# A change to a kernel

A Trainium2 kernel in Tile for eight cores. Each change is traced through the code before it is run; then its result is given, and at the end why.

## The reference

~~~python
import math
import jax, jax.numpy as jnp
from jax import lax
import numpy as np
D_MODEL = 1024
BATCH = 1
SEQ = 1024
DEPTH = 1
PLE_DIM = 256
N_DIFF_HEADS = 8
DIFF_HEAD_DIM = 64
DIFF_V_DIM = 2 * DIFF_HEAD_DIM
N_RET_HEADS = 4
RET_KEY_DIM = 128
RET_VAL_DIM = 2 * RET_KEY_DIM
D_FF = 4 * D_MODEL
Q_BLOCK = 128
RET_CHUNK = 128
EPS = 1e-6
DIFF_QK_W = N_DIFF_HEADS * 2 * DIFF_HEAD_DIM
DIFF_V_W = N_DIFF_HEADS * DIFF_V_DIM
RET_QK_W = N_RET_HEADS * RET_KEY_DIM
RET_V_W = N_RET_HEADS * RET_VAL_DIM
IN_SPLITS = (DIFF_QK_W, DIFF_QK_W, DIFF_V_W,
             RET_QK_W, RET_QK_W, RET_V_W, RET_V_W,
             D_MODEL, D_MODEL)
D_IN = sum(IN_SPLITS)
kernel_name = "hybrid_diffattn_retention_gated_block"
def rms_norm(x, g):
    xf = x.astype(jnp.float32)
    y = xf * lax.rsqrt(jnp.mean(xf * xf, axis=-1, keepdims=True) + EPS)
    return (y * g.astype(jnp.float32)).astype(x.dtype)
def alibi_slopes(n_heads):
    return 2.0 ** (-8.0 * jnp.arange(1, n_heads + 1, dtype=jnp.float32) / n_heads)
def diff_attention(q, k, v, lam):
    B, S, H, _, d = q.shape
    e = v.shape[-1]
    n_blocks = S // Q_BLOCK
    scale = d ** -0.5
    kpos = jnp.arange(S)
    slopes = alibi_slopes(H)[:, None, None, None]
    def block(i):
        start = i * Q_BLOCK
        qb = lax.dynamic_slice_in_dim(q, start, Q_BLOCK, axis=1)
        s = jnp.einsum('bqhcd,bkhcd->bhcqk', qb, k).astype(jnp.float32) * scale
        qpos = start + jnp.arange(Q_BLOCK)
        dist = (qpos[:, None] - kpos[None, :]).astype(jnp.float32)
        logits = jnp.where(dist >= 0, s - slopes * dist, -jnp.inf)
        probs = jax.nn.softmax(logits, axis=-1)
        a = probs[:, :, 0] - lam * probs[:, :, 1]
        return jnp.einsum('bhqk,bkhe->bqhe', a.astype(v.dtype), v)
    out = lax.map(block, jnp.arange(n_blocks))
    return out.transpose(1, 0, 2, 3, 4).reshape(B, S, H, e)
def retention(q, k, v):
    B, S, H, dk = q.shape
    dv = v.shape[-1]
    C = RET_CHUNK
    n_chunks = S // C
    dt = q.dtype
    log_gamma = jnp.log(1.0 - 2.0 ** (-5.0 - jnp.arange(H, dtype=jnp.float32)))
    pos = jnp.arange(C, dtype=jnp.float32)
    rel = pos[:, None] - pos[None, :]
    decay_intra = jnp.where(rel >= 0, jnp.exp(log_gamma[:, None, None] * rel), 0.0).astype(dt)
    q_decay = jnp.exp(log_gamma[None, :] * (pos[:, None] + 1.0)).astype(dt)
    k_decay = jnp.exp(log_gamma[:, None] * (C - 1.0 - pos[None, :])).astype(dt)
    chunk_decay = jnp.exp(log_gamma * C).astype(dt)
    k = k * (dk ** -0.5)
    to_chunks = lambda t: t.reshape(B, n_chunks, C, H, t.shape[-1]).transpose(1, 0, 2, 3, 4)
    qc, kc, vc = to_chunks(q), to_chunks(k), to_chunks(v)
    def step(R, inp):
        qi, ki, vi = inp
        s = jnp.einsum('bnhk,bmhk->bhnm', qi, ki) * decay_intra
        intra = jnp.einsum('bhnm,bmhv->bnhv', s, vi)
        cross = jnp.einsum('bnhk,bhkv->bnhv', qi, R) * q_decay[None, :, :, None]
        R_new = R * chunk_decay[None, :, None, None] + jnp.einsum('bmhk,bmhv,hm->bhkv', ki, vi, k_decay)
        return R_new, intra + cross
    R0 = jnp.zeros((B, H, dk, dv), dt)
    _, out = lax.scan(step, R0, (qc, kc, vc))
    return out.transpose(1, 0, 2, 3, 4).reshape(B, S, H, dv)
def setup_float32(seed: int = 0) -> dict:
    key = jax.random.key(0)
    ks = jax.random.split(key, 24)
    f32 = jnp.float32
    nrm = lambda k, shape, s: (jax.random.normal(k, shape, f32) * s)
    gain = lambda k, shape: 1.0 + 0.02 * jax.random.normal(k, shape, f32)
    L = DEPTH
    return {
        "x": nrm(ks[0], (BATCH, SEQ, D_MODEL), 1.0),
        "p": nrm(ks[1], (DEPTH, BATCH, SEQ, PLE_DIM), 1.0),
        "g_mix": gain(ks[2], (L, D_MODEL)),
        "w_in": nrm(ks[3], (L, D_MODEL, D_IN), D_MODEL ** -0.5),
        "lam_q1": nrm(ks[4], (L, DIFF_HEAD_DIM), 0.1),
        "lam_k1": nrm(ks[5], (L, DIFF_HEAD_DIM), 0.1),
        "lam_q2": nrm(ks[6], (L, DIFF_HEAD_DIM), 0.1),
        "lam_k2": nrm(ks[7], (L, DIFF_HEAD_DIM), 0.1),
        "g_diff_sub": gain(ks[8], (L, DIFF_V_DIM)),
        "g_ret_sub": gain(ks[9], (L, N_RET_HEADS, RET_VAL_DIM)),
        "w_branch_diff": nrm(ks[10], (L, DIFF_V_W, D_MODEL), DIFF_V_W ** -0.5),
        "w_branch_ret": nrm(ks[11], (L, RET_V_W, D_MODEL), RET_V_W ** -0.5),
        "w_out": nrm(ks[12], (L, D_MODEL, D_MODEL), D_MODEL ** -0.5),
        "g_mlp": gain(ks[13], (L, D_MODEL)),
        "w_ff1": nrm(ks[14], (L, D_MODEL, D_FF), D_MODEL ** -0.5),
        "w_ff2": nrm(ks[15], (L, D_FF, D_MODEL), D_FF ** -0.5),
        "g_ple": gain(ks[16], (L, D_MODEL)),
        "w_ple_gate": nrm(ks[17], (L, D_MODEL, D_MODEL), D_MODEL ** -0.5),
        "w_ple": nrm(ks[18], (L, PLE_DIM, D_MODEL), PLE_DIM ** -0.5),
        "g_final": gain(ks[19], (D_MODEL,)),
    }
def reference_float32(x, p, g_mix, w_in, lam_q1, lam_k1, lam_q2, lam_k2, g_diff_sub, g_ret_sub,
              w_branch_diff, w_branch_ret, w_out, g_mlp, w_ff1, w_ff2, g_ple, w_ple_gate,
              w_ple, g_final):
    B, S, _ = x.shape
    split_idx = list(np.cumsum(IN_SPLITS)[:-1])
    for i in range(DEPTH):
        h = rms_norm(x, g_mix[i])
        proj = h @ w_in[i]
        qa, ka, va, qr, kr, vr, gr, gate_a, gate_r = jnp.split(proj, split_idx, axis=-1)
        lam_init = 0.8 - 0.6 * math.exp(-0.3 * i)
        lam = (jnp.exp(jnp.sum(lam_q1[i] * lam_k1[i]).astype(jnp.float32))
               - jnp.exp(jnp.sum(lam_q2[i] * lam_k2[i]).astype(jnp.float32)) + lam_init)
        qa = qa.reshape(B, S, N_DIFF_HEADS, 2, DIFF_HEAD_DIM)
        ka = ka.reshape(B, S, N_DIFF_HEADS, 2, DIFF_HEAD_DIM)
        va = va.reshape(B, S, N_DIFF_HEADS, DIFF_V_DIM)
        ya = diff_attention(qa, ka, va, lam)
        ya = (rms_norm(ya, g_diff_sub[i]) * (1.0 - lam_init)).reshape(B, S, DIFF_V_W)
        qr = qr.reshape(B, S, N_RET_HEADS, RET_KEY_DIM)
        kr = kr.reshape(B, S, N_RET_HEADS, RET_KEY_DIM)
        vr = vr.reshape(B, S, N_RET_HEADS, RET_VAL_DIM)
        yr = rms_norm(retention(qr, kr, vr), g_ret_sub[i]).reshape(B, S, RET_V_W)
        yr = jax.nn.silu(gr) * yr
        mixed = (jax.nn.sigmoid(gate_a) * (ya @ w_branch_diff[i])
                 + jax.nn.sigmoid(gate_r) * (yr @ w_branch_ret[i]))
        x = x + mixed @ w_out[i]
        h2 = rms_norm(x, g_mlp[i])
        x = x + jnp.square(jax.nn.relu(h2 @ w_ff1[i])) @ w_ff2[i]
        gate_p = jax.nn.sigmoid(rms_norm(x, g_ple[i]) @ w_ple_gate[i])
        x = x + gate_p * (p[i] @ w_ple[i])
    return rms_norm(x, g_final)
_drawn_inputs = setup_float32
def setup_float32(seed=0):
    import zlib
    import numpy as np
    out = dict(_drawn_inputs(seed))
    spreads = {}
    factors = {'g_mix': 2.93,
     'lam_k1': 4.391,
     'lam_q2': 4.605,
     'g_diff_sub': 178.721,
     'g_ret_sub': 75.953,
     'g_mlp': 10.022,
     'g_ple': 200.0,
     'g_final': 22.994,
     'p': 8.0,
     'w_ple_gate': 8.0,
     'w_ple': 8.0}
    for name, (base, spread) in spreads.items():
        noise = np.random.default_rng([zlib.crc32(name.encode()), seed]).standard_normal(out[name].shape)
        drawn = base * np.exp(spread * noise) if base else spread * noise
        out[name] = __import__('jax').numpy.asarray(drawn.astype(out[name].dtype))
    for name, factor in factors.items():
        out[name] = (out[name] * factor).astype(out[name].dtype)
    return out
def setup_inputs():
    return {k: jnp.asarray(v).astype(jnp.bfloat16) for k, v in setup_float32(0).items()}
def reference(**inputs):
    out = reference_float32(**{k: v.astype(jnp.float32) for k, v in inputs.items()})
    return jax.tree.map(lambda v: v.astype(jnp.bfloat16), out)
~~~

## The kernel

This version passes the check below.

~~~python
import numpy as np
from contextlib import ExitStack
import concourse.bass as bass
import concourse.tile as tile
from concourse import mybir
from concourse.libnrt import PhysicalAddress, get_dma_mask_from_physical, logical_to_physical_core_id
F32 = mybir.dt.float32
F16 = mybir.dt.float16
BF16 = mybir.dt.bfloat16
ACT = mybir.ActivationFunctionType
ALU = mybir.AluOpType
GROUPS = [list(range(8))]
EPS = 1e-6
P = 128
NT = 8
def input_shard_spec():
    return {}
def _tables():
    f = np.float64
    ident = np.eye(P, dtype=np.float16)
    q = np.arange(P)[:, None].astype(f)
    u = np.arange(1024)[None, :].astype(f)
    bias = np.zeros((8, P, 1024), np.float16)
    for h in range(8):
        slope = 2.0 ** (-(h + 1))
        dist = q + 896 - u
        bias[h] = np.where(dist >= 0, -slope * dist, -60000.0).astype(np.float16)
    m = np.arange(P).astype(f)
    dm = np.zeros((8, P, P), np.float16)
    cst = np.zeros((8, P, 2), np.float32)
    qd = np.zeros((8, P, P), np.float32)
    for c in range(8):
        g = np.log(1.0 - 2.0 ** (-5.0 - (c // 2)))
        dm[c] = np.where(m[None, :] >= m[:, None], np.exp(-g * (m[:, None] + 1)), 0.0)
        cst[c, :, 0] = np.exp(g * (P - 1 - m))
        cst[c, :, 1] = np.exp(g * P)
        qd[c] = np.exp(g * (m + 1))[None, :]
    return ident, bias, dm, cst, qd
def kernel(tc, ins, outs):
    nc = tc.nc
    out = outs[0]
    ident_np, bias_np, dm_np, cst_np, qd_np = _tables()
    ident_d = nc.inline_tensor(ident_np, name="ident_tab")
    bias_d = nc.inline_tensor(bias_np, name="bias_tab")
    dm_d = nc.inline_tensor(dm_np, name="dm_tab")
    cst_d = nc.inline_tensor(cst_np, name="cst_tab")
    qd_d = nc.inline_tensor(qd_np, name="qd_tab")
    pid = nc.sync.partition_id()
    w_in = ins["w_in"]
    with ExitStack() as st:
        const = st.enter_context(tc.sbuf_pool(name="const", bufs=1))
        ring = st.enter_context(tc.sbuf_pool(name="ring", bufs=13))
        small = st.enter_context(tc.sbuf_pool(name="small", bufs=4))
        attn_stack = ExitStack()
        attn = attn_stack.enter_context(tc.sbuf_pool(name="attn", bufs=1))
        ps_stack = ExitStack()
        sps = ps_stack.enter_context(tc.psum_pool(name="sps", bufs=2))
        mm = ps_stack.enter_context(tc.psum_pool(name="mm", bufs=2))
        at = ps_stack.enter_context(tc.psum_pool(name="at", bufs=1))
        def slot(shape, dt=BF16):
            return ring.tile(shape, dt, name="w", tag="w")
        def load_cols(src):
            r = []
            for j in range(src.shape[1] // 512):
                t = slot([P, NT, 512])
                nc.sync.dma_start(out=t[:], in_=src[:, j * 512:(j + 1) * 512].rearrange("(k p) c -> p k c", p=P))
                r.append(t)
            return r
        def w_sec(dst, off):
            nc.sync.dma_start(
                out=dst, in_=w_in[0, :, bass.ds(off, P)].rearrange("(k p) c -> p k c", p=P)
            )
        head = pid // 2
        ident = const.tile([P, P], F16, name="ident")
        xs = [slot([P, 4, 1024]) for _ in range(2)]
        def load_x(t):
            nc.sync.dma_start(out=xs[t // 4][:, t % 4, :], in_=ins["x"][0, t * P:(t + 1) * P, :])
        load_x(0)
        load_x(1)
        grow = const.tile([40, P], BF16, name="grow")
        nc.sync.dma_start(out=ident[:], in_=ident_d[:, :])
        for j, n in enumerate(("g_mix", "g_mlp", "g_ple", "g_final", "g_ret_sub")):
            src = ins[n][:] if n == "g_final" else ins[n].rearrange("l h v -> (l h v)") if n == "g_ret_sub" else ins[n][0, :]
            nc.sync.dma_start(out=grow[j * 8:(j + 1) * 8, :], in_=src.rearrange("(k p) -> k p", p=P))
        load_x(2)
        load_x(3)
        wq = slot([P, NT, 384])
        w_sec(wq[:, :, 0:128], pid * 128)
        w_sec(wq[:, :, 128:256], pid * 128 + 1024)
        for t in range(4, 8):
            load_x(t)
        w_sec(wq[:, :, 256:384], pid * 128 + 2048)
        biasT = attn.tile([P, 1024], F16, name="biasT")
        nc.sync.dma_start(out=biasT[:], in_=bias_d[bass.ds(pid, 1), :, :].rearrange("o p f -> p (o f)"))
        lamt = const.tile([P, 4, 64], BF16, name="lamt")
        for j, n in enumerate(("lam_q1", "lam_k1", "lam_q2", "lam_k2")):
            nc.sync.dma_start(out=lamt[:, j, :], in_=ins[n][0, :].partition_broadcast(P))
        wr = slot([P, NT, 256])
        w_sec(wr[:, :, 0:128], head * 128 + 3072)
        w_sec(wr[:, :, 128:256], head * 128 + 3584)
        wv = slot([P, NT, 256])
        w_sec(wv[:, :, 0:128], pid * 128 + 4096)
        w_sec(wv[:, :, 128:256], pid * 128 + 5120)
        dmT = attn.tile([P, P], F16, name="dmT")
        nc.sync.dma_start(out=dmT[:], in_=dm_d[bass.ds(pid, 1), :, :].rearrange("o p f -> p (o f)"))
        qd = attn.tile([P, P], F32, name="qd")
        nc.sync.dma_start(out=qd[:], in_=qd_d[bass.ds(pid, 1), :, :].rearrange("o p f -> p (o f)"))
        cst = const.tile([P, 2], F32, name="cst")
        nc.sync.dma_start(out=cst[:], in_=cst_d[bass.ds(pid, 1), :, :].rearrange("o p f -> p (o f)"))
        kdec, cdec = cst[:, 0:1], cst[:, 1:2]
        gcol = const.tile([P, 1], BF16, name="gcol")
        nc.sync.dma_start(out=gcol[:], in_=ins["g_diff_sub"][0, :].rearrange("(p o) -> p o", o=1))
        hT = [ring.tile([P, NT, 512], F16, name="hT", tag="hT", bufs=2) for _ in range(2)]
        misc = slot([P, 4, 1024])
        xown, pown = misc[:, 2, :], misc[:, 3, 0:256]
        nc.sync.dma_start(out=xown, in_=ins["x"][0, bass.ds(pid * 128, 128), :])
        nc.sync.dma_start(out=pown, in_=ins["p"][0, 0, bass.ds(pid * 128, 128), :])
        wga = load_cols(w_in[0, :, 6144:7168])
        wgr = load_cols(w_in[0, :, 7168:8192])
        wpl = misc[:, 0:2, :]
        nc.sync.dma_start(out=wpl, in_=ins["w_ple"][0, :, :].rearrange("(k p) c -> p k c", p=P))
        wbr = load_cols(ins["w_branch_ret"][0, :, :])
        wbd = load_cols(ins["w_branch_diff"][0, :, :])
        wo = load_cols(ins["w_out"][0, :, :])
        wf1 = load_cols(ins["w_ff1"][0, :, :])
        wf2 = {}
        for b, fh in ((0, 0), (1, 0), (0, 1), (1, 1), (2, 0), (2, 1), (3, 0), (3, 1)):
            t = wf2[b, fh] = slot([P, 16, 256])
            nc.sync.dma_start(out=t[:], in_=ins["w_ff2"][0, fh * 2048:(fh + 1) * 2048, b * 256:(b + 1) * 256]
                              .rearrange("(k p) c -> p k c", p=P))
        wpg = load_cols(ins["w_ple_gate"][0, :, :])
        nc.scalar.preload_act_table_set("natural_log_exp_and_others")
        eps = const.tile([P, 3], F32, name="eps")
        for j, v in enumerate((EPS, EPS / 256, EPS / 65536)):
            nc.vector.memset(eps[:, j:j + 1], v)
        mhalf = const.tile([P, 1], F32, name="mhalf")
        nc.vector.memset(mhalf[:], -0.5)
        ones = const.tile([P, P], BF16, name="ones")
        nc.vector.memset(ones[:], 1.0)
        identb = const.tile([P, P], BF16, name="identb")
        nc.vector.tensor_copy(identb[:], ident[:])
        gc32 = const.tile([P, 1], F32, name="gc32")
        lprod = const.tile([P, 2, 64], F32, name="lprod")
        lsum = const.tile([P, 2], F32, name="lsum")
        lexp = const.tile([P, 2], F32, name="lexp")
        neglam = const.tile([P, 1], F32, name="neglam")
        gT = const.tile([P, 5, NT], F32, name="gT")
        pg = at.tile([P, 40], BF16, name="pg", tag="pa")
        nc.tensor.transpose(pg[:], grow[:], identb[0:40, 0:40])
        nc.vector.tensor_copy(gT[:], pg[:].rearrange("p (j k) -> p j k", k=NT))
        G_MLP, G_PLE, G_RET = 1.0 / 16, 1.0 / 256, 64.0
        nc.vector.tensor_scalar(gT[:, 1, :], gT[:, 1, :], G_MLP, None, ALU.mult)
        nc.vector.tensor_scalar(gT[:, 2, :], gT[:, 2, :], G_PLE, None, ALU.mult)
        X3 = 1.0 / 16
        nc.vector.tensor_scalar(gT[:, 4, :], gT[:, 4, :], G_RET, None, ALU.mult)
        def rstd_to(r, ss, n, scale=1.0):
            s2 = scale * scale
            nc.vector.tensor_scalar(r, ss, s2 / n, EPS * s2, ALU.mult, ALU.add)
            nc.gpsimd.tensor_tensor(r, r, mhalf[:, 0:r.shape[1]], ALU.pow)
        def rstd_wide(r, ss, n, j=0):
            nc.scalar.activation(r, ss, ACT.Ln, scale=(1.0, G_MLP ** 2, G_PLE ** 2)[j] / n, bias=eps[:, j:j + 1])
            nc.scalar.activation(r, r, ACT.Exp, scale=-0.5)
        def rstd_of(ss, n, name):
            r = small.tile([P, 1], F32, name=name)
            rstd_to(r[:], ss, n)
            return r
        qz = attn.tile([P, 2, 1024], F16, name="qz")
        nc.gpsimd.memset(qz[64:128, 0, :], 0.0)
        nc.gpsimd.memset(qz[0:64, 1, :], 0.0)
        kT = attn.tile([P, 1024], F16, name="kT")
        vv = attn.tile([P, NT, P], F16, name="vv")
        qrT = attn.tile([P, 1024], F16, name="qrT")
        krT = attn.tile([P, 1024], F16, name="krT")
        vr = attn.tile([P, NT, P], F16, name="vr")
        sil = attn.tile([P, 1024], F16, name="sil")
        def normed(xt, h):
            sq = attn.tile([P, 1024], BF16, name="sq", tag="sq", bufs=1)
            ss = small.tile([P, 1], F32, name="ss")
            nc.scalar.activation(sq[:], xt, ACT.Square, accum_out=ss[:])
            r = rstd_of(ss[:], 1024, "r")
            nc.vector.tensor_scalar(h, xt, r[:], None, ALU.mult)
        def h_pair():
            return attn.tile([P, 2, 1024], F16, name="h", tag="lg", bufs=3)
        def start(c):
            h2 = [h_pair() for _ in range(2)]
            hs = [h2[t // 2][:, t % 2, :] for t in range(4)]
            for t in range(4):
                normed(xs[c][:, t, :], hs[t])
            for k2 in range(4):
                pool, tag = ((mm, "mm"), (at, ("pa", "po")[k2 // 2]))[k2 % 2]
                pt = pool.tile([P, 2, 512], F16, name="pt", tag=tag)
                for k in range(2):
                    for t in range(4):
                        nc.tensor.transpose(pt[:, k, t * P:(t + 1) * P],
                                            hs[t][:, (k2 * 2 + k) * P:(k2 * 2 + k + 1) * P], ident[:])
                for k in range(2):
                    kk = k2 * 2 + k
                    if k2 % 2 == 0:
                        nc.vector.tensor_scalar(hT[c][:, kk, :], pt[:, k, :], gT[:, 0, kk:kk + 1], None, ALU.mult)
                    else:
                        nc.scalar.activation(hT[c][:, kk, :], pt[:, k, :], ACT.Copy, scale=gT[:, 0, kk:kk + 1])
        def projT(w, j, c):
            ps = mm.tile([P, 512], F32, name="ps", tag="mm")
            for k in range(NT):
                nc.tensor.matmul(ps[:], w[:, k, j * P:(j + 1) * P], hT[c][:, k, :],
                                 start=(k == 0), stop=(k == NT - 1))
            return ps
        def proj_attn(c):
            cs = slice(c * 512, (c + 1) * 512)
            ps = projT(wq, 0, c)
            nc.scalar.activation(qz[0:64, 0, cs], ps[0:64, :], ACT.Copy, scale=0.125)
            nc.vector.tensor_scalar(qz[64:128, 1, cs], ps[64:128, :], 0.125, None, ALU.mult)
            ps = projT(wq, 1, c)
            nc.scalar.copy(kT[:, cs], ps[:])
            ps = mm.tile([P, 4, P], F32, name="ps", tag="mm")
            for t in range(4):
                for k in range(NT):
                    nc.tensor.matmul(ps[:, t, :], hT[c][:, k, t * P:(t + 1) * P], wq[:, k, 256:384],
                                     start=(k == 0), stop=(k == NT - 1))
            nc.vector.tensor_copy(vv[:, c * 4:c * 4 + 4, :], ps[:])
        yaT = attn.tile([P, NT, P], F16, name="yaT")
        def att_scores(i):
            n = (i + 1) * P
            l2 = small.tile([P, 2], F32, name="l2")
            pexp = []
            for c in range(2):
                lg = attn.tile([P, 1024], F32, name="lg", tag="lg", bufs=3)
                last = 3.0e38
                for n0 in range(0, n, 512):
                    n1 = min(n, n0 + 512)
                    sc = sps.tile([P, 512], F32, name="sc", tag="sc")
                    nc.tensor.matmul(sc[:, :n1 - n0], qz[:, c, i * P:(i + 1) * P], kT[:, n0:n1], start=True, stop=True)
                    mx = small.tile([P, 1], F32, name="mx", bufs=6)
                    nc.vector.tensor_tensor_reduce(
                        out=lg[:, n0:n1], in0=sc[:, :n1 - n0], in1=biasT[:, 1024 - n + n0:1024 - n + n1], scale=-1.0,
                        scalar=last, op0=ALU.add, op1=ALU.min, accum_out=mx[:])
                    last = mx[:]
                pe = attn.tile([P, 1024], F16, name="pe", tag="pe", bufs=4)
                nc.scalar.activation(pe[:, :n], lg[:, :n], ACT.Exp, scale=-1.0, bias=mx[:], accum_out=l2[:, c:c + 1])
                pexp.append(pe)
            return pexp, l2
        def att_out(i, pexp, l2):
            n = (i + 1) * P
            rec = small.tile([P, 2], F32, name="rec")
            nc.vector.reciprocal(rec[:], l2[:])
            p0, p1 = pexp
            nc.vector.tensor_scalar(p0[:, :n], p0[:, :n], rec[:, 0:1], None, ALU.mult)
            nc.vector.tensor_scalar(p1[:, :n], p1[:, :n], rec[:, 1:2], neglam[:], ALU.mult, ALU.mult)
            nc.vector.tensor_tensor(p0[:, :n], p0[:, :n], p1[:, :n], ALU.add)
            aT = attn.tile([P, NT, P], F16, name="aT", tag="aT", bufs=2)
            pa = at.tile([P, NT, P], F16, name="pa", tag="pa")
            for k in range(i + 1):
                nc.tensor.transpose(pa[:, k, :], p0[:, k * P:(k + 1) * P], ident[:])
            nc.scalar.copy(aT[:, 0:i + 1, :], pa[:, 0:i + 1, :])
            po = at.tile([P, 2, P], F32, name="po", tag="po")
            for k in range(i + 1):
                nc.tensor.matmul(po[:, 0, :], vv[:, k, :], aT[:, k, :], start=(k == 0), stop=(k == i))
            sq2 = attn.tile([P, P], BF16, name="sq2", tag="sq2", bufs=2)
            nc.scalar.activation(sq2[:], po[:, 0, :], ACT.Square)
            nc.tensor.matmul(po[:, 1, :], ones[:], sq2[:], start=True, stop=True)
            rb = attn.tile([P, P], F32, name="rb", tag="rb", bufs=2)
            rstd_wide(rb[:], po[:, 1, :], 128)
            nc.vector.scalar_tensor_tensor(yaT[:, i, :], po[:, 0, :], gc32[:], rb[:], ALU.mult, ALU.mult)
        pend = []
        def attention(i):
            if i < NT:
                pend.append((i, *att_scores(i)))
            if i == NT or len(pend) > 1:
                att_out(*pend.pop(0))
        yrT = attn.tile([P, NT, P], F16, name="yrT")
        ssr = attn.tile([P, NT, P], F32, name="ssr")
        R = attn.tile([P, NT, P], F32, name="R")
        R16 = attn.tile([P, NT, P], F16, name="R16")
        def sigmoid(ps):
            e = attn.tile([P, 512], F32, name="e", tag="e", bufs=2)
            nc.scalar.activation(e[:], ps, ACT.Exp, scale=-1.0)
            nc.vector.tensor_scalar(e[:], e[:], 1.0e30, 1.0, ALU.min, ALU.add)
            nc.scalar.activation(e[:], e[:], ACT.Ln)
            return e
        def proj_ret(c):
            cs = slice(c * 512, (c + 1) * 512)
            ps = projT(wr, 0, c)
            nc.vector.tensor_tensor(qrT[:, cs].rearrange("p (j r) -> p j r", j=4), ps[:].rearrange("p (j r) -> p j r", j=4),
                                    qd[:].unsqueeze(1).broadcast_to([P, 4, P]), ALU.mult)
            ps = projT(wr, 1, c)
            nc.scalar.activation(krT[:, cs], ps[:], ACT.Copy, scale=float(128 ** -0.5))
            ps = mm.tile([P, 4, P], F32, name="ps", tag="mm")
            for t in range(4):
                for k in range(NT):
                    nc.tensor.matmul(ps[:, t, :], hT[c][:, k, t * P:(t + 1) * P], wv[:, k, 0:128],
                                     start=(k == 0), stop=(k == NT - 1))
            nc.scalar.copy(vr[:, c * 4:c * 4 + 4, :], ps[:])
            ps = projT(wv, 1, c)
            gr = attn.tile([P, 512], F16, name="gr", tag="gr", bufs=1)
            nc.vector.tensor_scalar(gr[:], ps[:], 1.0 / G_RET, None, ALU.mult)
            e = sigmoid(ps[:])
            nc.scalar.activation(e[:], e[:], ACT.Exp, scale=-1.0)
            nc.vector.tensor_tensor(sil[:, cs], gr[:], e[:], ALU.mult)
        def retention(c):
            ps = mm.tile([P, 4, P], F32, name="ps", tag="rt")
            pk = mm.tile([P, 4, P], F16, name="pk", tag="rt")
            for j in range(4):
                cs = slice((c * 4 + j) * P, (c * 4 + j + 1) * P)
                nc.tensor.matmul(ps[:, j, :], krT[:, cs], qrT[:, cs], start=True, stop=True)
            for j in range(4):
                cs = slice((c * 4 + j) * P, (c * 4 + j + 1) * P)
                nc.tensor.transpose(pk[:, j, :], krT[:, cs], ident[:])
            s16 = attn.tile([P, 4, P], F16, name="s16", tag="s16", bufs=2)
            nc.vector.tensor_tensor(s16[:], ps[:], dmT[:].unsqueeze(1).broadcast_to([P, 4, P]), ALU.mult)
            kd = attn.tile([P, 4, P], F16, name="kd", tag="kd", bufs=2)
            nc.scalar.activation(kd[:], pk[:], ACT.Copy, scale=kdec)
            pr = mm.tile([P, 4, P], F32, name="pr", tag="rt")
            for j in range(4):
                nc.tensor.matmul(pr[:, j, :], kd[:, j, :], vr[:, c * 4 + j, :], start=True, stop=True)
            for j in range(4):
                i = c * 4 + j
                if i == NT - 1:
                    break
                if i == 0:
                    nc.vector.tensor_copy(R[:, 1, :], pr[:, 0, :])
                else:
                    nc.vector.scalar_tensor_tensor(R[:, i + 1, :], R[:, i, :], cdec, pr[:, j, :], ALU.mult, ALU.add)
            rs = slice(c * 4 + 1, min(c * 4 + 5, NT))
            nc.scalar.copy(R16[:, rs, :], R[:, rs, :])
            po = mm.tile([P, 4, P], F32, name="po", tag="rt")
            for j in range(4):
                i = c * 4 + j
                cs = slice(i * P, (i + 1) * P)
                nc.tensor.matmul(po[:, j, :], vr[:, i, :], s16[:, j, :], start=True, stop=(i == 0))
                if i > 0:
                    nc.tensor.matmul(po[:, j, :], R16[:, i, :], qrT[:, cs], start=False, stop=True)
            c4 = slice(c * 4, c * 4 + 4)
            sq4 = attn.tile([P, 4, P], BF16, name="sq4", tag="sq4", bufs=2)
            nc.scalar.activation(sq4[:], po[:], ACT.Square)
            nc.vector.tensor_tensor(yrT[:, c4, :], po[:], sil[:, c * 512:(c + 1) * 512].rearrange("p (j r) -> p j r", j=4), ALU.mult)
            p2 = mm.tile([P, 4, P], F32, name="p2", tag="rt")
            nc.tensor.matmul(p2[:], ones[:], sq4[:], start=True, stop=True)
            nc.scalar.copy(ssr[:, c4, :], p2[:])
        def a2a(*pairs):
            with tc.collective(replica_groups=GROUPS, shared_outs=[d[:] for d, _ in pairs], sems=len(pairs)) as cc:
                for sem, (dst, src) in zip(cc.sems, pairs):
                    inc = cc.remote_dma_broadcast_einops(dst[:], src[:], remote_sem=sem, rearrange="R p S f -> S p R f")
                    cc.wait_inc(sem, inc, acquire=[dst[:]])
        xT = const.tile([P, NT, P], BF16, name="xT")
        hown = attn.tile([P, NT, P], F16, name="hown")
        xg = const.tile([P, NT, P], F16, name="xg")
        def own_rows():
            pt = mm.tile([P, NT, P], BF16, name="ptx", tag="rt")
            for k in range(NT):
                nc.tensor.transpose(pt[:, k, :], xown[:, k * P:(k + 1) * P], identb[:])
            nc.vector.tensor_copy(xT[:], pt[:])
            h = h_pair()[:, 0, :]
            normed(xown, h)
            pt = mm.tile([P, NT, P], F16, name="pth", tag="rt")
            for k in range(NT):
                nc.tensor.transpose(pt[:, k, :], h[:, k * P:(k + 1) * P], ident[:])
            nc.vector.tensor_tensor(hown[:], pt[:], gT[:, 0, :].unsqueeze(2).broadcast_to([P, NT, P]), ALU.mult)
            nc.gpsimd.tensor_tensor(xg[:], xT[:], gT[:, 1, :].unsqueeze(2).broadcast_to([P, NT, P]), ALU.mult)
        start(0)
        proj_attn(0)
        start(1)
        nc.vector.tensor_scalar(gc32[:], gcol[:], 0.8, None, ALU.mult)
        for j in range(2):
            nc.vector.tensor_tensor(lprod[:, j, :], lamt[:, 2 * j, :], lamt[:, 2 * j + 1, :], ALU.mult)
        nc.vector.reduce_sum(lsum[:], lprod[:], axis=mybir.AxisListType.X)
        nc.scalar.activation(lexp[:], lsum[:], ACT.Exp)
        nc.vector.scalar_tensor_tensor(neglam[:], lexp[:, 1:2], -0.2, lexp[:, 0:1], ALU.add, ALU.subtract)
        attention(0)
        attention(1)
        proj_attn(1)
        own_rows()
        attention(2)
        attention(3)
        proj_ret(0)
        retention(0)
        attention(4)
        proj_ret(1)
        attention(5)
        retention(1)
        attention(6)
        rxy = ring.tile([P, 2, NT, P], F16, name="rxy", tag="hT", bufs=2)
        ssA = ring.tile([P, NT, P], F32, name="ssA", tag="hT", bufs=2)
        yrR, yaA = rxy[:, 0], rxy[:, 1]
        a2a((yrR, yrT), (ssA, ssr))
        attention(7)
        attention(8)
        ssH = attn.tile([P, 4, P], F32, name="ssH", tag="lg", bufs=3)
        nc.vector.tensor_tensor(ssH[:], ssA[:, 0::2, :], ssA[:, 1::2, :], ALU.add)
        rstd_wide(ssH[:], ssH[:], 256)
        for k in range(NT):
            nc.vector.scalar_tensor_tensor(yrR[:, k, :], yrR[:, k, :], gT[:, 4, k:k + 1], ssH[:, k // 2, :], ALU.mult, ALU.mult)
        a2a((yaA, yaT))
        sg = const.tile([P, 2, NT, P], F16, name="sg")
        for a, w in enumerate((wga, wgr)):
            for hf in range(2):
                ps = mm.tile([P, 4, P], F32, name="ps", tag="mm")
                for j in range(4):
                    for k in range(NT):
                        nc.tensor.matmul(ps[:, j, :], w[hf][:, k, j * P:(j + 1) * P], hown[:, k, :],
                                         start=(k == 0), stop=(k == NT - 1))
                d = sg[:, a, hf * 4:hf * 4 + 4, :]
                e = sigmoid(ps[:].rearrange("p j r -> p (j r)"))
                nc.scalar.activation(d, e[:].rearrange("p (j r) -> p j r", j=4), ACT.Exp, scale=-1.0)
        p16 = attn.tile([P, 256], F16, name="p16")
        nc.vector.tensor_copy(p16[:], pown)
        ppt = mm.tile([P, 2, P], F16, name="ppt", tag="rt")
        for k in range(2):
            nc.tensor.transpose(ppt[:, k, :], p16[:, k * P:(k + 1) * P], ident[:])
        pT = attn.tile([P, 2, P], F16, name="pT")
        nc.vector.tensor_copy(pT[:], ppt[:])
        hp = const.tile([P, NT, P], F16, name="hp")
        for hf in range(2):
            ps = mm.tile([P, 4, P], F32, name="ps", tag="mm")
            for j in range(4):
                n = hf * 4 + j
                for k in range(2):
                    nc.tensor.matmul(ps[:, j, :], wpl[:, k, n * P:(n + 1) * P], pT[:, k, :], start=(k == 0), stop=(k == 1))
            nc.scalar.activation(hp[:, hf * 4:hf * 4 + 4, :], ps[:], ACT.Copy, scale=0.5 * X3)
        ps_stack.close()
        attn_stack.close()
        late = st.enter_context(tc.sbuf_pool(name="late", bufs=1, reuse_waits="tile"))
        rp = st.enter_context(tc.psum_pool(name="rp", bufs=8, reuse_waits="tile"))
        def bank():
            return rp.tile([P, 512], F32, name="b", tag="b")
        def stage(w, rhs, evict, ks=6):
            pss = [bank() for _ in range(4)]
            for lo, hi in ((0, ks), (ks, NT)):
                for n in range(4):
                    for k in range(lo, hi):
                        nc.tensor.matmul(pss[n][:, 0:P], w[0][:, k, n * P:(n + 1) * P], rhs[:, k, :],
                                         start=(k == 0), stop=(k == NT - 1))
                    if hi == NT:
                        evict(n, pss[n][:, 0:P])
            for n in range(4, 8):
                ps = bank()
                for k in range(NT):
                    nc.tensor.matmul(ps[:, 0:P], w[1][:, k, (n - 4) * P:(n - 3) * P], rhs[:, k, :],
                                     start=(k == 0), stop=(k == NT - 1))
                evict(n, ps[:, 0:P])
        mr = late.tile([P, NT, P], F32, name="mr")
        m16 = late.tile([P, NT, P], F16, name="m16")
        def ev_ret(n, ps):
            nc.vector.tensor_tensor(mr[:, n, :], ps, sg[:, 1, n, :], ALU.mult)
        def ev_diff(n, ps):
            t = late.tile([P, P], F32, name="t", tag="t", bufs=3)
            nc.vector.tensor_tensor(t[:], ps, sg[:, 0, n, :], ALU.mult)
            nc.vector.tensor_tensor(m16[:, n, :], t[:], mr[:, n, :], ALU.add)
        stage(wbr, yrR, ev_ret)
        stage(wbd, yaA, ev_diff)
        x1T = late.tile([P, NT, P], F32, name="x1T")
        x1g = late.tile([P, NT, P], F16, name="x1g")
        ss1 = bank()
        def ssq_add(acc, src, n):
            sq = late.tile([P, P], BF16, name="sqb", tag="sqb", bufs=3)
            nc.scalar.activation(sq[:], src, ACT.Square)
            nc.tensor.matmul(acc, ones[:], sq[:], start=(n == 0), stop=(n == NT - 1))
        def ev_out(n, ps):
            nc.vector.scalar_tensor_tensor(x1g[:, n, :], ps, gT[:, 1, n:n + 1], xg[:, n, :], ALU.mult, ALU.add)
            nc.vector.tensor_tensor(x1T[:, n, :], ps, xT[:, n, :], ALU.add)
            ssq_add(ss1[:, 0:P], x1T[:, n, :], n)
        stage(wo, m16, ev_out)
        r1 = late.tile([P, P], F32, name="r1")
        rstd_wide(r1[:], ss1[:, 0:P], 1024, 1)
        fT = late.tile([P, 32, P], F16, name="fT")
        r1b = r1[:].unsqueeze(1).broadcast_to([P, 4, P])
        def ev_ff1(b, ps):
            u = late.tile([P, 4, P], F32, name="u", tag="u", bufs=2)
            nc.vector.tensor_tensor(u[:], ps[:].rearrange("p (j r) -> p j r", j=4), r1b, ALU.mult)
            nc.vector.scalar_tensor_tensor(fT[:, b * 4:b * 4 + 4, :], u[:], 0.0, u[:], ALU.max, ALU.mult)
        for b in range(8):
            ps = bank()
            for j in range(4):
                for k in range(NT):
                    nc.tensor.matmul(ps[:, j * P:(j + 1) * P], wf1[b][:, k, j * P:(j + 1) * P], x1g[:, k, :],
                                     start=(k == 0), stop=(k == NT - 1))
            ev_ff1(b, ps)
        x2T = late.tile([P, NT, P], F32, name="x2T")
        x2g = late.tile([P, NT, P], F16, name="x2g")
        ss2 = bank()
        def ev_ff2(n, ps):
            nc.vector.tensor_tensor(x2T[:, n, :], ps, x1T[:, n, :], ALU.add)
            nc.vector.tensor_scalar(x2g[:, n, :], x2T[:, n, :], gT[:, 2, n:n + 1], None, ALU.mult)
            ssq_add(ss2[:, 0:P], x2T[:, n, :], n)
        def ff2_half(ps, n, fh):
            w = wf2[n // 2, fh]
            for f in range(16):
                nc.tensor.matmul(ps[:, 0:P], w[:, f, (n % 2) * P:(n % 2 + 1) * P], fT[:, fh * 16 + f, :],
                                 start=(fh == 0 and f == 0), stop=(fh == 1 and f == 15))
        pss = [bank() for _ in range(4)]
        for fh in range(2):
            for n in range(4):
                ff2_half(pss[n], n, fh)
                if fh:
                    ev_ff2(n, pss[n][:, 0:P])
        for n in range(4, 8):
            ps = bank()
            ff2_half(ps, n, 0)
            ff2_half(ps, n, 1)
            ev_ff2(n, ps[:, 0:P])
        r2 = late.tile([P, P], F32, name="r2")
        rstd_wide(r2[:], ss2[:, 0:P], 1024, 2)
        nc.scalar.activation(small.tile([P, 1], F32, name="tl")[:], r2[:, 0:1], ACT.Tanh)
        x3 = late.tile([P, NT, P], F16, name="x3")
        x3g = late.tile([P, NT, P], F16, name="x3g")
        ss3 = bank()
        pts = [rp.tile([P, 4, P], F16, name="pt3", tag="b") for _ in range(2)]
        nc.vector.scalar_tensor_tensor(x2T[:], x2T[:], X3, hp[:], ALU.mult, ALU.add)
        r2b = r2[:].unsqueeze(1).broadcast_to([P, 2, P])
        pps = []
        for n in range(0, NT, 2):
            ps = bank()[:, 0:256].rearrange("p (j r) -> p j r", j=2)
            pps.append(ps)
            for j in range(2):
                for k in range(NT):
                    nc.tensor.matmul(ps[:, j, :], wpg[n // 4][:, k, (n % 4 + j) * P:(n % 4 + j + 1) * P], x2g[:, k, :],
                                     start=(k == 0), stop=(k == NT - 1))
        for n in range(0, NT, 2):
            n2 = slice(n, n + 2)
            u = late.tile([P, 2, P], F32, name="gu", tag="gu", bufs=3)
            nc.vector.tensor_tensor(u[:], pps[n // 2], r2b, ALU.mult)
            nc.scalar.activation(u[:], u[:], ACT.Tanh, scale=0.5)
            nc.vector.tensor_tensor(u[:], u[:], hp[:, n2, :], ALU.mult)
            nc.vector.tensor_tensor(x3[:, n2, :], u[:], x2T[:, n2, :], ALU.add)
            sq = late.tile([P, 2, P], BF16, name="sqc", tag="sqc", bufs=3)
            nc.scalar.activation(sq[:], x3[:, n2, :], ACT.Square)
            for j in range(2):
                nc.vector.tensor_scalar(x3g[:, n + j, :], x3[:, n + j, :], gT[:, 3, n + j:n + j + 1], None, ALU.mult)
                nc.tensor.matmul(ss3[:, 0:1], sq[:, j, :], ones[:, 0:1], start=(n + j == 0), stop=(n + j == NT - 1))
                nc.tensor.transpose(pts[n // 4][:, n % 4 + j, :], x3g[:, n + j, :], ident[:])
        r3 = late.tile([P, 1], F32, name="r3")
        nc.vector.tensor_scalar(r3[:], ss3[:, 0:1], 1.0 / 1024, EPS * X3 * X3, ALU.mult, ALU.add)
        nc.gpsimd.tensor_tensor(r3[:], r3[:], mhalf[:], ALU.pow)
        yo = [late.tile([P, 512], BF16, name=f"yo{i}") for i in range(2)]
        nc.scalar.activation(yo[0][:], pts[0][:].rearrange("p j r -> p (j r)"), ACT.Copy, scale=r3[:])
        nc.vector.tensor_scalar(yo[1][:], pts[1][:].rearrange("p j r -> p (j r)"), r3[:], None, ALU.mult)
        every = [ring.tile([P, NT, 512], BF16, name="every", tag="hT", bufs=2) for _ in range(2)]
        with tc.collective(replica_groups=GROUPS, shared_outs=[e[:] for e in every], sems=2) as cc:
            for arm in tc.SwitchCoreId([mybir.EngineType.Pool], n=256):
                rank = arm.logical % 8
                phys = [logical_to_physical_core_id(arm.logical - rank + q, arm.node_id_4, trn_type="TRN2") for q in range(8)]
                to = PhysicalAddress.from_phys(phys[0], node_id=arm.node_id_4)
                masks = [get_dma_mask_from_physical(q, phys[0]) for q in phys]
                for hf in range(2):
                    cc.remote_dma(every[hf][:, rank, :], yo[hf][:], remote_sem=cc.sems[hf], pid=to.pnc,
                                  routing_id=to.rid, dma_engine_mask=masks[rank])
                if rank == 0:
                    for hf in range(2):
                        cc.wait_inc(cc.sems[hf], sum(bin(m).count("1") for m in masks), acquire=[every[hf][:]])
        with tc.If(pid == 0):
            for hf in range(2):
                nc.sync.dma_start(out=out[0, :, hf * 512:(hf + 1) * 512].rearrange("(r p) f -> p r f", p=P), in_=every[hf][:])
~~~

## The check

Each version is built for the chip and then run in the instruction-level simulator with its race detector on. The run must end, and the outputs must be finite and agree with the reference within bounds. A version can fail by a data race, a semaphore race, a deadlock, NaN or inf, wrong values, a read of memory that it has not written, or a refusal by the build. The simulator fills memory that was never written with NaN and refuses most reads of bytes that still belong to an earlier tile. Tile gives a tile its slot at its first write; tiles of one tag take their slots in the order in which the code first writes them, while other ready work may be reordered; a deadlock over slots is found when the kernel is built.

## Change 1, to the kernel above

~~~diff
--- before.py
+++ after.py
@@ -63,7 +63,9 @@
             r = []
             for j in range(src.shape[1] // 512):
                 t = slot([P, NT, 512])
-                nc.sync.dma_start(out=t[:], in_=src[:, j * 512:(j + 1) * 512].rearrange("(k p) c -> p k c", p=P))
+                for k in (0, 4):
+                    nc.sync.dma_start(out=t[:, k:k + 4, :], in_=src[k * P:(k + 4) * P, j * 512:(j + 1) * 512]
+                                      .rearrange("(k p) c -> p k c", p=P))
                 r.append(t)
             return r
         def w_sec(dst, off):
@@ -77,10 +79,10 @@
             nc.sync.dma_start(out=xs[t // 4][:, t % 4, :], in_=ins["x"][0, t * P:(t + 1) * P, :])
         load_x(0)
         load_x(1)
-        grow = const.tile([40, P], BF16, name="grow")
+        grow = const.tile([32, P], BF16, name="grow")
         nc.sync.dma_start(out=ident[:], in_=ident_d[:, :])
-        for j, n in enumerate(("g_mix", "g_mlp", "g_ple", "g_final", "g_ret_sub")):
-            src = ins[n][:] if n == "g_final" else ins[n].rearrange("l h v -> (l h v)") if n == "g_ret_sub" else ins[n][0, :]
+        for j, n in enumerate(("g_mix", "g_mlp", "g_ple", "g_final")):
+            src = ins[n][:] if n == "g_final" else ins[n][0, :]
             nc.sync.dma_start(out=grow[j * 8:(j + 1) * 8, :], in_=src.rearrange("(k p) -> k p", p=P))
         load_x(2)
         load_x(3)
@@ -108,8 +110,12 @@
         cst = const.tile([P, 2], F32, name="cst")
         nc.sync.dma_start(out=cst[:], in_=cst_d[bass.ds(pid, 1), :, :].rearrange("o p f -> p (o f)"))
         kdec, cdec = cst[:, 0:1], cst[:, 1:2]
-        gcol = const.tile([P, 1], BF16, name="gcol")
-        nc.sync.dma_start(out=gcol[:], in_=ins["g_diff_sub"][0, :].rearrange("(p o) -> p o", o=1))
+        gcol = const.tile([P, 2], BF16, name="gcol")
+        nc.sync.dma_start(
+            out=gcol[:, 1:2],
+            in_=ins["g_ret_sub"].rearrange("l h v -> (l h v)")[bass.ds(pid * 128, 128)].rearrange("(p o) -> p o", o=1),
+        )
+        nc.sync.dma_start(out=gcol[:, 0:1], in_=ins["g_diff_sub"][0, :].rearrange("(p o) -> p o", o=1))
         hT = [ring.tile([P, NT, 512], F16, name="hT", tag="hT", bufs=2) for _ in range(2)]
         misc = slot([P, 4, 1024])
         xown, pown = misc[:, 2, :], misc[:, 3, 0:256]
@@ -126,12 +132,15 @@
         wf2 = {}
         for b, fh in ((0, 0), (1, 0), (0, 1), (1, 1), (2, 0), (2, 1), (3, 0), (3, 1)):
             t = wf2[b, fh] = slot([P, 16, 256])
-            nc.sync.dma_start(out=t[:], in_=ins["w_ff2"][0, fh * 2048:(fh + 1) * 2048, b * 256:(b + 1) * 256]
-                              .rearrange("(k p) c -> p k c", p=P))
+            for k in (0, 8):
+                r0 = fh * 2048 + k * P
+                nc.sync.dma_start(out=t[:, k:k + 8, :], in_=ins["w_ff2"][0, r0:r0 + 1024, b * 256:(b + 1) * 256]
+                                  .rearrange("(k p) c -> p k c", p=P))
         wpg = load_cols(ins["w_ple_gate"][0, :, :])
         nc.scalar.preload_act_table_set("natural_log_exp_and_others")
-        eps = const.tile([P, 3], F32, name="eps")
-        for j, v in enumerate((EPS, EPS / 256, EPS / 65536)):
+        G_MLP, G_PLE, G_RET = 1.0 / 16, 1.0 / 256, 1.0 / 4096
+        eps = const.tile([P, 4], F32, name="eps")
+        for j, v in enumerate((EPS, EPS * G_MLP ** 2, EPS * G_PLE ** 2, EPS * G_RET ** 2)):
             nc.vector.memset(eps[:, j:j + 1], v)
         mhalf = const.tile([P, 1], F32, name="mhalf")
         nc.vector.memset(mhalf[:], -0.5)
@@ -139,26 +148,24 @@
         nc.vector.memset(ones[:], 1.0)
         identb = const.tile([P, P], BF16, name="identb")
         nc.vector.tensor_copy(identb[:], ident[:])
-        gc32 = const.tile([P, 1], F32, name="gc32")
+        gc32 = const.tile([P, 2], F32, name="gc32")
         lprod = const.tile([P, 2, 64], F32, name="lprod")
         lsum = const.tile([P, 2], F32, name="lsum")
         lexp = const.tile([P, 2], F32, name="lexp")
         neglam = const.tile([P, 1], F32, name="neglam")
-        gT = const.tile([P, 5, NT], F32, name="gT")
-        pg = at.tile([P, 40], BF16, name="pg", tag="pa")
-        nc.tensor.transpose(pg[:], grow[:], identb[0:40, 0:40])
+        gT = const.tile([P, 4, NT], F32, name="gT")
+        pg = at.tile([P, 32], BF16, name="pg", tag="pa")
+        nc.tensor.transpose(pg[:], grow[:], identb[0:32, 0:32])
         nc.vector.tensor_copy(gT[:], pg[:].rearrange("p (j k) -> p j k", k=NT))
-        G_MLP, G_PLE, G_RET = 1.0 / 16, 1.0 / 256, 64.0
         nc.vector.tensor_scalar(gT[:, 1, :], gT[:, 1, :], G_MLP, None, ALU.mult)
         nc.vector.tensor_scalar(gT[:, 2, :], gT[:, 2, :], G_PLE, None, ALU.mult)
         X3 = 1.0 / 16
-        nc.vector.tensor_scalar(gT[:, 4, :], gT[:, 4, :], G_RET, None, ALU.mult)
         def rstd_to(r, ss, n, scale=1.0):
             s2 = scale * scale
             nc.vector.tensor_scalar(r, ss, s2 / n, EPS * s2, ALU.mult, ALU.add)
             nc.gpsimd.tensor_tensor(r, r, mhalf[:, 0:r.shape[1]], ALU.pow)
         def rstd_wide(r, ss, n, j=0):
-            nc.scalar.activation(r, ss, ACT.Ln, scale=(1.0, G_MLP ** 2, G_PLE ** 2)[j] / n, bias=eps[:, j:j + 1])
+            nc.scalar.activation(r, ss, ACT.Ln, scale=(1.0, G_MLP ** 2, G_PLE ** 2, G_RET ** 2)[j] / n, bias=eps[:, j:j + 1])
             nc.scalar.activation(r, r, ACT.Exp, scale=-0.5)
         def rstd_of(ss, n, name):
             r = small.tile([P, 1], F32, name=name)
@@ -260,15 +267,15 @@
             nc.tensor.matmul(po[:, 1, :], ones[:], sq2[:], start=True, stop=True)
             rb = attn.tile([P, P], F32, name="rb", tag="rb", bufs=2)
             rstd_wide(rb[:], po[:, 1, :], 128)
-            nc.vector.scalar_tensor_tensor(yaT[:, i, :], po[:, 0, :], gc32[:], rb[:], ALU.mult, ALU.mult)
+            nc.vector.scalar_tensor_tensor(yaT[:, i, :], po[:, 0, :], gc32[:, 0:1], rb[:], ALU.mult, ALU.mult)
         pend = []
         def attention(i):
             if i < NT:
                 pend.append((i, *att_scores(i)))
             if i == NT or len(pend) > 1:
                 att_out(*pend.pop(0))
-        yrT = attn.tile([P, NT, P], F16, name="yrT")
-        ssr = attn.tile([P, NT, P], F32, name="ssr")
+        msg = attn.tile([P, NT, 192], F32, name="msg")
+        yrT, ssr = msg[:, :, 0:64].bitcast(F16), msg[:, :, 64:192]
         R = attn.tile([P, NT, P], F32, name="R")
         R16 = attn.tile([P, NT, P], F16, name="R16")
         def sigmoid(ps):
@@ -292,7 +299,7 @@
             nc.scalar.copy(vr[:, c * 4:c * 4 + 4, :], ps[:])
             ps = projT(wv, 1, c)
             gr = attn.tile([P, 512], F16, name="gr", tag="gr", bufs=1)
-            nc.vector.tensor_scalar(gr[:], ps[:], 1.0 / G_RET, None, ALU.mult)
+            nc.vector.tensor_scalar(gr[:], ps[:], gc32[:, 1:2], None, ALU.mult)
             e = sigmoid(ps[:])
             nc.scalar.activation(e[:], e[:], ACT.Exp, scale=-1.0)
             nc.vector.tensor_tensor(sil[:, cs], gr[:], e[:], ALU.mult)
@@ -359,7 +366,8 @@
         start(0)
         proj_attn(0)
         start(1)
-        nc.vector.tensor_scalar(gc32[:], gcol[:], 0.8, None, ALU.mult)
+        nc.vector.tensor_scalar(gc32[:, 0:1], gcol[:, 0:1], 0.8, None, ALU.mult)
+        nc.vector.tensor_scalar(gc32[:, 1:2], gcol[:, 1:2], G_RET, None, ALU.mult)
         for j in range(2):
             nc.vector.tensor_tensor(lprod[:, j, :], lamt[:, 2 * j, :], lamt[:, 2 * j + 1, :], ALU.mult)
         nc.vector.reduce_sum(lsum[:], lprod[:], axis=mybir.AxisListType.X)
@@ -378,17 +386,18 @@
         attention(5)
         retention(1)
         attention(6)
-        rxy = ring.tile([P, 2, NT, P], F16, name="rxy", tag="hT", bufs=2)
-        ssA = ring.tile([P, NT, P], F32, name="ssA", tag="hT", bufs=2)
-        yrR, yaA = rxy[:, 0], rxy[:, 1]
-        a2a((yrR, yrT), (ssA, ssr))
+        rmsg = ring.tile([P, NT, 192], F32, name="rmsg", tag="hT", bufs=2)
+        yaA = ring.tile([P, NT, P], F16, name="yaA", tag="hT", bufs=2)
+        yrR, ssA = rmsg[:, :, 0:64].bitcast(F16), rmsg[:, :, 64:192]
+        a2a((rmsg, msg))
         attention(7)
         attention(8)
         ssH = attn.tile([P, 4, P], F32, name="ssH", tag="lg", bufs=3)
         nc.vector.tensor_tensor(ssH[:], ssA[:, 0::2, :], ssA[:, 1::2, :], ALU.add)
-        rstd_wide(ssH[:], ssH[:], 256)
-        for k in range(NT):
-            nc.vector.scalar_tensor_tensor(yrR[:, k, :], yrR[:, k, :], gT[:, 4, k:k + 1], ssH[:, k // 2, :], ALU.mult, ALU.mult)
+        rstd_wide(ssH[:], ssH[:], 256, 3)
+        for k in range(0, NT, 4):
+            yh = yrR[:, k:k + 4, :].rearrange("p (h o) r -> p h o r", o=2)
+            nc.vector.tensor_tensor(yh, yh, ssH[:, k // 2:k // 2 + 2, :].unsqueeze(2).broadcast_to([P, 2, 2, P]), ALU.mult)
         a2a((yaA, yaT))
         sg = const.tile([P, 2, NT, P], F16, name="sg")
         for a, w in enumerate((wga, wgr)):
~~~

### Trace

1. The diff in order.
- `load_cols`: one DMA per slot becomes two, rows `k*P:(k+4)*P` into `t[:, k:k+4, :]`.
- `grow`: 40 rows become 32, and `g_ret_sub` leaves the list.
- `gcol`: [P,2]; column 1 gets a `pid`-indexed slice of `g_ret_sub`.
- `wf2`: two DMAs per slot.
- `G_RET` becomes 1/4096 and moves up; `eps` becomes [P,4].
- `gc32`: [P,2]. `gT`: [P,4,NT]. `pg`: 32 columns. The `gT[:, 4, :]` scaling goes.
- `rstd_wide`: a fourth scale.
- `att_out`: reads `gc32[:, 0:1]`.
- `yrT` and `ssr` become views of `msg` [P,8,192] F32.
- `gr`: scaled by `gc32[:, 1:2]`.
- `gc32`: two writes.
- `rmsg` and `yaA` replace `rxy` and `ssA` in tag `hT`; the first `a2a` has one pair.
- The normalisation of `yrR`: eight instructions become two.

2. Do the split loads cover each slot? In `load_cols`, k=0 takes rows 0..511 into blocks 0..3, and k=4 takes rows 512..1023 into blocks 4..7. For `wf2`, fh=0 has r0 = 0 and 1024, and fh=1 has r0 = 2048 and 3072. Each moves 1024 rows, hence 8 blocks, into `t[:, 0:8]` or `t[:, 8:16]`. All 16 blocks are written.

3. Can the extra DMAs stall the `w` ring? Slots by first write are xs 2, wq, wr, wv, misc (6), wga 2, wgr 2, wbr 2 (12), then wbd 2 (14). With 13 bufs, the second wbd tile waits for `xs[0]`, whose readers run in `start(0)` and need only earlier loads. The first half takes the slot and the second half follows on the same queue, so the first-write order is unchanged. The readers of an early tile never need a later tile of the ring that waits for its slot. No cycle appears.

4. Does any reader still use row 4 of `gT`? `own_rows` uses rows 0 and 1; the late part uses 1, 2 and 3. The only row-4 readers, the `yrR` loop and the `G_RET` scaling, are removed. `grow` rows 0..31 are written by four DMAs of 8 rows. The transpose maps [32,128] to `pg` [128,32] with `identb[0:32, 0:32]`, and the copy to [P,4,8] has 32 elements. It closes.

5. Does `gcol` hold the right bytes? Column 1 on core pid is elements pid*128..pid*128+127 of the flattened (h v), while `wv` columns come from `pid * 128 + 4096`, the same value channels. On core 3 that is 384..511, head 1, second half. Old code indexed `gT[:, 4, k]` by source core k, which is the same block. Both columns arrive before the `gc32` writes through Tile's tracked dependencies.

6. Could the two 2-byte-wide DMAs into adjacent columns harm each other? The Trainium skill's DMA page says that transfers below 512 B make the SDMA read-modify-write. It does not say that bytes outside the addressed ones are lost, and the named destinations are disjoint: bytes 0..1 and 2..3 of a partition. The operands are element-aligned. No shown line makes this an overlapping access.

7. Is `gc32[:, 1:2]` written before its first reader? Its write follows `start(1)`; the first reader is `proj_ret(0)`, after `attention(3)`. Both are VectorE, and Tile inserts the semaphore for the read after write. The scalar is F32 [P,1], its stream is one PSUM input and the output is SBUF F16, which is legal. `gc32[:, 0:1]` for `att_out` is written at the same place as before, ahead of `attention(1)`, which pops the first `att_out`.

8. Does the algebra hold? The wanted value is po·silu·g·rstd. Now `yrT` = po·silu·g·G_RET. `rstd_wide(..., 256, 3)` computes exp(-0.5·ln(G²·ss/256 + EPS·G²)) = rstd/G_RET. The product is po·silu·g·rstd. `eps[:, 3:4]` is 1e-6/4096², about 6e-14, written by the loop over four values. The other three equal the old EPS, EPS/256 and EPS/65536.

9. Does F16 still hold the values? g is about 76, so the factor is 76/4096, about 1/54, against 1/64 before; `gr`, `sil` and `yrT` move by about a fifth. The in-place result of the normalisation is the same quantity as before, with g and rstd applied. The Ln argument is about 6e-8 times the mean square, an ordinary fp32 number. No overflow follows.

10. Does the packing fit? 128 F16 elements fill 64 words, and 128 F32 fill the next 128, total 192. `yrT` view: F16 row step 384, offset 0; `ssr`: words 64..191. For c=0, rows 0..3 of both parts are written; for c=1, rows 4..7. Every word of `msg` is written before `a2a` reads `msg[:]`. ScalarE and VectorE write disjoint words of one tile, and a coarser dependency would only delay. Bitcasting an F32 slice whose last dim is contiguous to F16 keeps every row aligned; the printed lines show nothing against it.

11. Do the exchange and its semaphore agree? `"R p S f -> S p R f"` has f=192 on both sides and S=R=8. `len(pairs)` is 1, so there is one semaphore, one increment and `acquire=[rmsg[:]]`, the form of the second `a2a`. Core S receives from R at `rmsg[:, R, :]`, so `yrR[:, k]` and `ssA[:, k]` come from core k.

12. Do the `hT` slots work? The slot is 8·512·2 = 8192 bytes; `rmsg` needs 8·192·4 = 6144 and `yaA` 2048. First writes run `hT[0]`, `hT[1]`, `rmsg` in the first `a2a`, `yaA` in the second, `every` twice. `hT[0]` and `hT[1]` are last read in `proj_ret(0)` and `proj_ret(1)`, both before `rmsg` and `yaA`. `every` follows `stage(wbr)` and `stage(wbd)`, the last readers of `rmsg` and `yaA`. It closes.

13. Are the two normalising instructions legal and right? k=0 covers rows 0..3 as heads 0..1, with `ssH[:, 0:2]`; k=4 covers rows 4..7, with `ssH[:, 2:4]`. The broadcast operand has free dims (step 128, 2), (0, 2), (1, 128): three, which fits the 3-D patterns the Trainium skill gives for the tensor-tensor layout. Output and in0 are identical patterns, so the in-place write is elementwise.

14. Space: `msg` is 6144 bytes, against 2048 + 4096 for the removed tiles; `gT` shrinks and the small tiles grow by bytes. Growth is negligible.

15. Weighing: no step left an open fault. The riskiest new access is the bitcast F16 view inside `msg` and `rmsg`, closed by the 64 + 128 = 192 word split with full coverage before `a2a((rmsg, msg))`. The forecast is a pass; the residual risk is the builder's handling of the strided bitcast and the two-byte column loads.

Verdict before the run: it passes the check (chance of passing: 85 in 100).

### Result

The version passed the check.

## Why change 1 passed

A near version produced NaN or inf:

~~~text
concourse.bass_interp.WorkerFailure: Worker process crashed during simulation: 2 (exit code 1)
Worker 2 raised bass_rust.NonfiniteError: msg_283 has 384 nan elements, 0.78125%
~~~

From that version to this one:

~~~diff
--- before.py
+++ after.py
@@ -275,6 +275,6 @@
             if i == NT or len(pend) > 1:
                 att_out(*pend.pop(0))
-        msg = attn.tile([P, NT, 384], F16, name="msg")
-        yrT, ssr = msg[:, :, 0:128], msg[:, :, 128:384].bitcast(F32)
+        msg = attn.tile([P, NT, 192], F32, name="msg")
+        yrT, ssr = msg[:, :, 0:64].bitcast(F16), msg[:, :, 64:192]
         R = attn.tile([P, NT, P], F32, name="R")
         R16 = attn.tile([P, NT, P], F16, name="R16")
@@ -387,7 +387,7 @@
         retention(1)
         attention(6)
-        rmsg = ring.tile([P, NT, 384], F16, name="rmsg", tag="hT", bufs=2)
+        rmsg = ring.tile([P, NT, 192], F32, name="rmsg", tag="hT", bufs=2)
         yaA = ring.tile([P, NT, P], F16, name="yaA", tag="hT", bufs=2)
-        yrR, ssA = rmsg[:, :, 0:128], rmsg[:, :, 128:384].bitcast(F32)
+        yrR, ssA = rmsg[:, :, 0:64].bitcast(F16), rmsg[:, :, 64:192]
         a2a((rmsg, msg))
         attention(7)
~~~

The risky line is `yrT, ssr = msg[:, :, 0:64].bitcast(F16), msg[:, :, 64:192]`: one message holds two dtypes, and the dtype of the view through which an operand is read decides how the simulator tests its bits; `a2a` reads `msg[:]` with no bitcast, so there it is the tile's own dtype. The near version declared `msg` F16 and put fp32 sums in it through `.bitcast(F32)`. Its run reports 384 NaN elements, 0.78125%, so 49152 elements were examined, which fits 128 x 384, one destination row of `msg` counted in F16 elements. In `retention`, `ones` as the stationary operand gives every partition the same sum, so 384 is three columns times 128 partitions: likely three fp32 sums whose low half has an all-ones F16 exponent with a non-zero mantissa. High halves would do so only for enormous sums.

Declaring `msg` F32 removes this. `ssr` is then real fp32. Each `yrT` pair is read as one fp32 word. An fp32 exponent of all ones needs bits 14 to 7 of the word's upper half set, which include all five F16 exponent bits; that upper F16 would itself be inf or NaN. Finite F16 pairs therefore never read as non-finite. `rmsg` is declared the same way.

That the check of the exchange's read goes by the dtype of the view `msg[:]`, which without a bitcast is the tile's, fits the message's count and from the diff, in which both versions place the same values at the same bytes and only the declared dtype differs; the bit rule is IEEE arithmetic. A same-dtype copy moves bytes, so harm on a chip is not expected, but that is not run.

The trace in hindsight. The forecast was right. Step 10 came nearest: it counted 64 + 128 = 192 words with full coverage and closed the bitcast with "the printed lines show nothing against it". It never asked what a checker sees when bits of one dtype are read in the other, so the real danger was passed by luck of the chosen dtype; step 15 named the right access but credited the word split. One slip was found: step 3 lists both `xs` tiles ahead of `wq` by first write, but `xs[1]` is first written by `load_x(4)`, after the first `w_sec` into `wq`; the 14th tile still waits for `xs[0]`, so its conclusion stands. The recounts of the ring (the second `wbd` tile is the 14th, against 13 buffers), the 8192-, 6144- and 2048-byte tiles, the 1/54 factor and 6e-14 agree with the code. The pass settles, for the simulator, step 15's doubts about the strided bitcast and the two-byte column loads.

To carry over. When a change packs F16 and fp32 data into one tile for an exchange, check how the packed bits read in the dtype of the view through which the exchange reads them, which is the tile's declared dtype only without a bitcast: finite F16 pairs are finite as fp32, but the low half of a finite fp32 can be an F16 NaN.
